# A change to a kernel

A Trainium2 kernel in Tile. Each change is traced through the code before it is run; then its result is given, and at the end why.

## The inputs

From the reference program:

~~~python
D_MODEL = 1024
BATCH = 1
SEQ = 1024
DEPTH = 1
N_MEM = 256
D_MIX = D_MODEL
ML_HEADS = 4
ML_DH = D_MIX // 2 // ML_HEADS
ML_W = ML_HEADS * ML_DH
ML_CHUNK = 64
CONV_W = 4
FX_HEADS = 8
FX_DH = (D_MIX - ML_W) // FX_HEADS
FX_W = FX_HEADS * FX_DH
Q_BLOCK = 128
X_HEADS = 4
X_DH = D_MODEL // X_HEADS
D_FF = 4 * D_MODEL
EPS = 1e-6
IN_SIZES = (2 * ML_W, ML_W, ML_W, ML_HEADS, ML_HEADS, FX_W, FX_W, FX_W, FX_HEADS)
IN_COLS = 4 * ML_W + 2 * ML_HEADS + 3 * FX_W + FX_HEADS
kernel_name = "hymba_mlstm_fox_hybrid"
_drawn_inputs = setup_inputs
def setup_inputs(seed: int = 0) -> dict:
    key = jax.random.key(seed)
    ks = jax.random.split(key, 24)
    f32 = jnp.float32
    def w(k, shape, fan_in):
        return jax.random.normal(k, shape, f32) * (fan_in ** -0.5)
    def gain(k, shape):
        return 1.0 + 0.1 * jax.random.normal(k, shape, f32)
    def small(k, shape):
        return 0.01 * jax.random.normal(k, shape, f32)
    return {
        "x": jax.random.normal(ks[0], (BATCH, SEQ, D_MODEL), f32),
        "mem": jax.random.normal(ks[1], (BATCH, N_MEM, D_MODEL), f32),
        "ln1": gain(ks[2], (DEPTH, D_MODEL)),
        "w_in": w(ks[3], (DEPTH, D_MODEL, IN_COLS), D_MODEL),
        "ml_conv_w": w(ks[4], (DEPTH, CONV_W, 2 * ML_W), CONV_W),
        "ml_conv_b": small(ks[5], (DEPTH, 2 * ML_W)),
        "ml_b_i": small(ks[6], (DEPTH, ML_HEADS)),
        "ml_b_f": 3.0 + 0.1 * jax.random.normal(ks[7], (DEPTH, ML_HEADS), f32),
        "ml_norm": gain(ks[8], (DEPTH, ML_W)),
        "fx_b_f": 3.0 + 0.1 * jax.random.normal(ks[9], (DEPTH, FX_HEADS), f32),
        "w_out": w(ks[10], (DEPTH, D_MIX, D_MODEL), D_MIX),
        "ln_x": gain(ks[11], (DEPTH, D_MODEL)),
        "ln_mem": gain(ks[12], (DEPTH, D_MODEL)),
        "w_xq": w(ks[13], (DEPTH, D_MODEL, D_MODEL), D_MODEL),
        "w_xkv": w(ks[14], (DEPTH, D_MODEL, 2 * D_MODEL), D_MODEL),
        "w_xo": w(ks[15], (DEPTH, D_MODEL, D_MODEL), D_MODEL),
        "ln2": gain(ks[16], (DEPTH, D_MODEL)),
        "w_ff1": w(ks[17], (DEPTH, D_MODEL, D_FF), D_MODEL),
        "w_ff2": w(ks[18], (DEPTH, D_FF, D_MODEL), D_FF),
        "ln_f": gain(ks[19], (D_MODEL,)),
    }
def setup_inputs(seed=0):
    import zlib
    import numpy as np
    out = dict(_drawn_inputs(seed))
    spreads = {}
    factors = {'ml_conv_b': 8.0,
     'ml_b_i': 64.0,
     'ml_b_f': 30.192,
     'fx_b_f': 31.696,
     'ln_x': 5.23,
     'ln_mem': 3.704}
    for name, (base, spread) in spreads.items():
        noise = np.random.default_rng([zlib.crc32(name.encode()), seed]).standard_normal(out[name].shape)
        drawn = base * np.exp(spread * noise) if base else spread * noise
        out[name] = __import__('jax').numpy.asarray(drawn.astype(out[name].dtype))
    for name, factor in factors.items():
        out[name] = (out[name] * factor).astype(out[name].dtype)
    return out
~~~

## The kernel

This version passes the check below.

~~~python
from contextlib import ExitStack
import numpy as np
import concourse.bass as bass
import concourse.tile as tile
from concourse import mybir
from concourse._compat import with_exitstack
F32 = mybir.dt.float32
F32R = mybir.dt.float32r
AF = mybir.ActivationFunctionType
ALU = mybir.AluOpType
PSUM = bass.MemoryType.PSUM
DRAM = bass.MemoryType.DRAM
P = 128
T = 1024
TH = 512
D = 1024
KT = D // P
NM = 256
MLH = 4
FXH = 8
FXD = 64
XH = 4
DFF = 4096
EPS = 1e-6
BIG = 1e30
def log1p_poly(degree=11):
    n = 400
    t = np.cos(np.pi * (np.arange(n) + 0.5) / n)
    x = (t + 1) / 2
    c = np.polynomial.chebyshev.Chebyshev.fit(x, np.log1p(x) / x, degree - 1, domain=[0, 1])
    return [float(v) for v in c.convert(kind=np.polynomial.Polynomial).coef[::-1]]
@with_exitstack
def hybrid_layer(ctx: ExitStack, tc: tile.TileContext, a: dict, out: bass.AP):
    nc = tc.nc
    v, s, g = nc.vector, nc.scalar, nc.gpsimd
    pool = ctx.enter_context(tc.tile_pool(name="sb", bufs=1))
    psum = ctx.enter_context(tc.tile_pool(name="ps", bufs=1, space=PSUM))
    dram = ctx.enter_context(tc.tile_pool(name="dr", bufs=1, space=DRAM))
    count = [0]
    def name(tag):
        count[0] += 1
        return f"{tag}_{count[0]}"
    def sb(tag, shape, bufs, dt=F32):
        return pool.tile(shape, dt, tag=tag, name=name(tag), bufs=bufs)
    def act(dt=F32R):
        return sb("act", [P, 8, TH], 6, dt)
    BUFS = dict(a=1, b=2, c=2, d=2, e=2, f=2, p=2, y=1)
    def w4(shape=(P, 1024), dt=F32):
        t = sb("w4", [P, 1024], 9, dt)[: shape[0]]
        return t.rearrange("p (a b) -> p a b", b=shape[2]) if len(shape) == 3 else t
    def z4():
        return sb("z4", [P, T + 3], 2)
    def w2(tag, n=512, dt=F32, p=P):
        return sb("r_" + tag, [P, 512], BUFS[tag], dt)[:p, :n]
    def col(tag, n=1, bufs=3):
        return sb("c_" + tag, [P, 8], bufs)[:, :n]
    def ps_tile(tag, bufs, width=512):
        return psum.tile([P, width], F32, tag=tag, name=name(tag), bufs=bufs)
    def sc():
        return ps_tile("sc", 2, 1024)
    def tp():
        return ps_tile("tp", 2)
    def ov_():
        return ps_tile("ov", 1)
    turn = [0]
    banks = ["mm", "tp", "tp"]
    def mm():
        turn[0] += 1
        tag = banks[turn[0] % len(banks)]
        return ps_tile(tag, 1 if tag == "mm" else 2)
    def const(n, shape, dt=F32):
        return pool.tile(shape, dt, tag=n, name=n, bufs=1)
    load = nc.sync.dma_start
    ones = const("ones", [P, 1])
    g.memset(ones, 1.0)
    ident = const("ident", [P, P])
    g.memset(ident, 1.0)
    g.affine_select(out=ident, in_=ident, pattern=[[-1, P]], compare_op=ALU.is_equal, fill=0.0, base=0, channel_multiplier=1)
    BF16 = mybir.dt.bfloat16
    identb = const("identb", [P, P], BF16)
    v.tensor_copy(identb, ident)
    causal = const("causal", [P, P], BF16)
    g.memset(causal, 0.0)
    g.affine_select(out=causal, in_=causal, pattern=[[-1, P]], compare_op=ALU.is_ge, fill=-BIG, base=0, channel_multiplier=1)
    half = const("half", [P, 8])
    g.memset(half, -0.5)
    vec = const("vec", [P, a["vec"].shape[1]])
    def split(hi, lo, src, scale=None):
        if scale is None:
            s.activation(hi, src, AF.Copy)
            v.tensor_tensor(out=lo, in0=src, in1=hi.bitcast(F32), op=ALU.subtract)
        else:
            s.activation(hi, src, AF.Copy, scale=scale)
            v.scalar_tensor_tensor(out=lo, in0=src, scalar=scale, in1=hi.bitcast(F32), op0=ALU.mult, op1=ALU.subtract)
    aid = [v]
    spare = {}
    def rotate(*tags):
        spare[tags] = spare.get(tags, -1) + 1
        return w2(tags[spare[tags] % len(tags)])
    def weights(src):
        raw = sb("wr", [P, 1024], 2)
        load(raw, src)
        hi = sb("wh", [P, 1024], 3, F32R)
        lo = sb("wl", [P, 1024], 3, F32R)
        s.activation(hi, raw, AF.Copy)
        aid[0].tensor_tensor(out=lo, in0=raw, in1=hi.bitcast(F32), op=ALU.subtract)
        return hi, lo
    def mm3(ps, w, x, first, last):
        nc.tensor.matmul(ps, w[1], x[0], start=first, stop=False)
        nc.tensor.matmul(ps, w[0], x[1], start=False, stop=False)
        nc.tensor.matmul(ps, w[0], x[0], start=False, stop=last)
    def both(pair, f):
        return f(pair[0]), f(pair[1])
    def rsqrt_cols(out_, sums, scale, n):
        var = col("var", n)
        v.tensor_scalar(out=var, in0=sums, scalar1=scale, scalar2=EPS, op0=ALU.mult, op1=ALU.add)
        y = col("y", n)
        g.tensor_tensor(out=y, in0=var, in1=half[:, :n], op=ALU.pow)
        t = col("t", n)
        v.tensor_tensor(out=t, in0=y, in1=y, op=ALU.mult)
        v.tensor_tensor(out=t, in0=t, in1=var, op=ALU.mult)
        v.tensor_scalar(out=t, in0=t, scalar1=-0.5, scalar2=1.5, op0=ALU.mult, op1=ALU.add)
        v.tensor_tensor(out=out_, in0=y, in1=t, op=ALU.mult)
    def spread(ps, cols, n):
        for t in range(n):
            nc.tensor.matmul(ps[:, t * P : (t + 1) * P], cols[:, t : t + 1].broadcast_to([P, P]), ident, start=True, stop=True)
    def sum_cols(ps, src, n):
        for t in range(n):
            nc.tensor.matmul(ps[:, t : t + 1], src[:, t * P : (t + 1) * P], ones, start=True, stop=True)
    def square_sum(acc, x, first):
        sq = acc if first else w2("c")
        s.activation(sq, x, AF.Square)
        if not first:
            v.tensor_tensor(out=acc, in0=sq, in1=acc, op=ALU.add)
    def rsqrt_row(acc, r, nt, parts=1):
        ps = ov_()
        for t in range(nt):
            for e in range(parts):
                at = (e * nt + t) * P
                nc.tensor.matmul(ps[:, t : t + 1], acc[:, at : at + P], ones, start=e == 0, stop=e == parts - 1)
        rsqrt_cols(r, ps[:, :nt], 1.0 / D, nt)
        rb = ov_()
        spread(rb, r, nt)
        return rb[:, : nt * P]
    def norm_spread(x):
        acc = w2("b")
        for k in range(KT):
            square_sum(acc, x[:, k], k == 0)
        return rsqrt_row(acc, col("r", 4), 4)
    def norm_split(x, gain, hi, lo):
        rb = norm_spread(x)
        for k in range(KT):
            h = w2("f")
            v.scalar_tensor_tensor(out=h, in0=x[:, k], scalar=vec[:, gain + k : gain + k + 1], in1=rb, op0=ALU.mult, op1=ALU.mult)
            split(hi[:, k], lo[:, k], h)
    row = const("row", [P, T])
    rcol = const("rcol", [P, 8])
    def proj(w, x, tiles, kn=KT, order=None, into=None):
        wv = both(w, lambda t: t.rearrange("p (k c) -> p k c", k=kn))
        for half, n in order or [(hf, n) for n in range(tiles) for hf in range(2)]:
            ps = mm() if into is None else into
            for k in range(kn):
                mm3(ps, both(wv, lambda t: t[:, k, n * P : (n + 1) * P]), both(x[half], lambda t: t[:, k]), k == 0, k == kn - 1)
            yield n, half, ps
    VEC = {}
    at = 0
    for n_, w_ in (("ln1", 8), ("ln_x", 8), ("ln_mem", 8), ("ln2", 8), ("ln_f", 8), ("conv_w", 32), ("conv_b", 8), ("ml_norm", 4), ("b_i", 1), ("b_f", 1)):
        VEC[n_] = at
        at += w_
    load(vec, a["vec"])
    kxd = dram.tile([XH, P, 2, 2, NM], F32, name="kxd")
    vxd = dram.tile([XH, P, 2, 2, NM], F32, name="vxd")
    hmd = dram.tile([P, 2, KT, NM], F32, name="hmd")
    row_m = const("row_m", [P, NM])
    rcol_m = const("rcol_m", [P, 2])
    def mem_prepare():
        acc = w2("b")
        for i in range(KT // 2):
            raw = w2("f")
            load(raw.rearrange("p (k c) -> p k c", k=2), a["mem"][:, 2 * i : 2 * i + 2])
            square_sum(acc, raw, i == 0)
            hi = w2("p", dt=F32R)
            for e in range(2):
                c = slice(e * NM, e * NM + NM)
                gain = vec[:, VEC["ln_mem"] + 2 * i + e :][:, 0:1]
                split(hi[:, c], raw[:, c].bitcast(F32R), raw[:, c], gain)
            for p_, t in enumerate((hi.bitcast(F32), raw)):
                load(hmd[:, p_, 2 * i : 2 * i + 2], t.rearrange("p (k c) -> p k c", k=2))
        s.activation(row_m, rsqrt_row(acc, rcol_m, 2, 2), AF.Copy)
    def mem_keys(hm, n):
        w = both(weights(a["w_xk"][n]), lambda t: t.rearrange("p (k c) -> p k c", k=KT))
        ps = mm()
        for k in range(KT):
            mm3(ps[:, :NM], both(w, lambda t: t[:, k]), (hm[:, 0, k], hm[:, 1, k]), k == 0, k == KT - 1)
        lo = w2("p", NM)
        with tc.high_priority():
            v.tensor_tensor(out=lo, in0=ps[:, :NM], in1=row_m, op=ALU.mult)
        hi = w2("p", NM, F32R)
        split(hi, lo.bitcast(F32R), lo)
        load(kxd[n // 2, :, 0, n % 2], hi.bitcast(F32))
        load(kxd[n // 2, :, 1, n % 2], lo)
    def mem_values(hm, hd):
        ws = [both(weights(a["w_xv"][hd, i]), lambda t: t.rearrange("p (k c) -> p k c", k=4)) for i in range(2)]
        for t in range(2):
            ps = mm()[:, :NM]
            for k in range(KT):
                x = (hm[:, 0, k, t * P : (t + 1) * P], hm[:, 1, k, t * P : (t + 1) * P])
                mm3(ps, x, both(ws[k // 4], lambda z: z[:, k % 4]), k == 0, k == KT - 1)
            o = w2("p", dt=F32R).rearrange("p (e c) -> p e c", e=2)
            with tc.high_priority():
                split(o[:, 0], o[:, 1], ps, rcol_m[:, t : t + 1])
            load(vxd[hd, :, :, t], o.bitcast(F32))
    wg_raw = z4()[:, : KT * 16].rearrange("p (k c) -> p k c", k=KT)
    load(wg_raw, a["w_gate"])
    xs = [act(F32), act(F32)]
    h = [(act(), act()), (act(), act())]
    for hf in range(2):
        for k in range(KT):
            load(xs[hf][:, k], a["x"][:, k, hf * TH : hf * TH + TH])
    for hf in range(2):
        acc = w2("b")
        for k in range(KT):
            split(h[hf][0][:, k], h[hf][1][:, k], xs[hf][:, k], vec[:, VEC["ln1"] + k :][:, 0:1])
            square_sum(acc, xs[hf][:, k], k == 0)
        s.activation(row[:, hf * TH : hf * TH + TH], rsqrt_row(acc, rcol[:, 4 * hf : 4 * hf + 4], 4), AF.Copy)
    GW = 12
    wg = w4((P, KT, P), F32R)
    g.memset(wg.bitcast(F32), 0.0)
    for src, dst in ((slice(0, 4), 0), (slice(4, 16), 64)):
        n_ = src.stop - src.start
        split(wg[:, :, dst : dst + n_], wg[:, :, dst + 32 : dst + 32 + n_], wg_raw[:, :, src])
    lf = w4((GW, T))
    ii = w4((GW, T))
    for hf in range(2):
        ps = mm()
        for k in range(KT):
            for p_ in (1, 0):
                nc.tensor.matmul(ps, wg[:, k], h[hf][p_][:, k], start=k == 0 and p_ == 1, stop=k == KT - 1 and p_ == 0)
        sl = slice(hf * TH, hf * TH + TH)
        for dst, q, b in ((ii, 0, "b_i"), (lf, 64, "b_f")):
            t = w2("c", p=GW)
            s.activation(t, ps[q + 32 : q + 32 + GW], AF.Copy)
            v.tensor_tensor(out=t, in0=ps[q : q + GW], in1=t, op=ALU.add)
            v.tensor_tensor(out=t, in0=t, in1=row[:GW, sl], op=ALU.mult)
            v.tensor_scalar(out=dst[:, sl], in0=t, scalar1=vec[0:GW, VEC[b] : VEC[b] + 1], scalar2=None, op0=ALU.add)
    e = w4((GW, T))
    s.activation(e, lf, AF.Abs)
    s.activation(e, e, AF.Exp, scale=-1.0)
    poly = log1p_poly()
    q = w4((GW, T))
    v.tensor_scalar(out=q, in0=e, scalar1=poly[0], scalar2=poly[1], op0=ALU.mult, op1=ALU.add)
    v.tensor_tensor(out=q, in0=q, in1=e, op=ALU.mult)
    for c in poly[2:]:
        v.scalar_tensor_tensor(out=q, in0=q, scalar=c, in1=e, op0=ALU.add, op1=ALU.mult)
    v.scalar_tensor_tensor(out=lf, in0=lf, scalar=0.0, in1=q, op0=ALU.min, op1=ALU.subtract)
    on = w4((GW, T))
    g.memset(on, 1.0)
    cum = e
    v.tensor_tensor_scan(out=cum, data0=on, data1=lf, initial=0.0, op0=ALU.mult, op1=ALU.add)
    rel = q
    v.tensor_tensor(out=rel, in0=ii, in1=cum, op=ALU.subtract)
    run = ii
    v.tensor_tensor_scan(out=run[0:MLH], data0=rel[0:MLH], data1=rel[0:MLH], initial=0.0, op0=ALU.max, op1=ALU.max)
    top = lf
    v.tensor_tensor(out=top[0:MLH], in0=cum[0:MLH], in1=run[0:MLH], op=ALU.add)
    neg = on
    v.tensor_scalar(out=neg[0:MLH], in0=run[0:MLH], scalar1=-1.0, scalar2=None, op0=ALU.mult)
    rows = dram.tile([MLH, T], F32, name="rows")
    load(rows, neg[0:MLH])
    gcol = const("gcol", [P, 8, MLH])
    emc = const("emc", [P, 8, MLH])
    for dst, src in ((gcol, rel), (emc, top)):
        tps = ov_()
        for j in range(8):
            nc.tensor.transpose(tps[:, j * MLH : (j + 1) * MLH], src[0:MLH, j * P : (j + 1) * P], ident[:MLH, :MLH])
        s.activation(dst.rearrange("p a b -> p (a b)"), tps[:, : 8 * MLH], AF.Copy if dst is gcol else AF.Exp, scale=1.0 if dst is gcol else -1.0)
    decay = dram.tile([2, 2, GW, T], F32, name="decay")
    cut = (w4(dt=F32R)[:GW], w4(dt=F32R)[:GW])
    for sign in range(2):
        split(cut[0], cut[1], cum, 1.0 - 2.0 * sign)
        for p_ in range(2):
            load(decay[sign, p_], cut[p_].bitcast(F32))
    def token_major(w_src, sink):
        for c in range(2):
            ws = [both(weights(w_src[c, i]), lambda t: t.rearrange("p (k c) -> p k c", k=4)) for i in range(2)]
            for t in range(8):
                hf, tt = divmod(t, 4)
                ps = mm()[:, 0:256]
                for k in range(KT):
                    x = both(h[hf], lambda z: z[:, k, tt * P : (tt + 1) * P])
                    mm3(ps, x, both(ws[k // 4], lambda z: z[:, k % 4]), k == 0, k == KT - 1)
                sink(t, c, ps)
    def conv_silu(n, hi, lo):
        w = weights(a["w_in"][n])
        z = z4()
        g.memset(z[:, 0:3], 0.0)
        for _, hf, ps in proj(w, h, 1):
            v.tensor_tensor(out=z[:, 3 + hf * TH : 3 + hf * TH + TH], in0=ps, in1=row[:, hf * TH : hf * TH + TH], op=ALU.mult)
        y = z4()[:, :T]
        cw = VEC["conv_w"] + 4 * n
        v.tensor_scalar(out=y, in0=z[:, 0:T], scalar1=vec[:, cw : cw + 1], scalar2=vec[:, VEC["conv_b"] + n : VEC["conv_b"] + n + 1], op0=ALU.mult, op1=ALU.add)
        for j in range(1, 4):
            v.scalar_tensor_tensor(out=y, in0=z[:, j : j + T], scalar=vec[:, cw + j : cw + j + 1], in1=y, op0=ALU.mult, op1=ALU.add)
        t = z[:, 0:T]
        s.activation(t, y, AF.Tanh, scale=0.5)
        v.scalar_tensor_tensor(out=y, in0=t, scalar=1.0, in1=y, op0=ALU.add, op1=ALU.mult)
        split(hi, lo, y, 0.5)
    mix = dram.tile([2, 2, P, KT, TH], F32, name="mix")
    mv = (act(), act())
    def mv_sink(t, c, ps):
        split(mv[0][:, t, c * 256 : c * 256 + 256], mv[1][:, t, c * 256 : c * 256 + 256], ps, rcol[:, t : t + 1])
    def ml_head(hd, q, k, og):
        fac = col("fac", 8)
        nums = []
        dens = col("dens", 8)
        sqs = col("sqs", 8)
        for hf in range(2):
            nmb = w2("a")
            load(nmb, rows[hd : hd + 1, hf * TH : hf * TH + TH].broadcast_to([P, TH]))
            num = ov_()
            acc = w2("b")
            last = 4 * hf + 3
            for j in range(last + 1):
                d0 = max(0, j - 4 * hf)
                c0 = min(d0 * P, 256)
                if j % 2 == 0:
                    spp = sc()
                sp = spp[:, j % 2 * 512 : j % 2 * 512 + 512]
                ks = both(k, lambda z: z[:, j * P : (j + 1) * P])
                mm3(sp[:, c0:], ks, both(q, lambda z: z[:, hf * TH + c0 : hf * TH + TH]), True, True)
                wt = acc if j == 0 else w2("c")
                s.activation(wt[:, c0:], nmb[:, c0:], AF.Exp, bias=gcol[:, j, hd : hd + 1])
                if j >= 4 * hf:
                    n_ = d0 * P + P - c0
                    g.affine_select(out=wt[:, c0 : c0 + n_], in_=wt[:, c0 : c0 + n_], pattern=[[1, n_]], compare_op=ALU.is_ge, fill=0.0, base=c0 - d0 * P, channel_multiplier=-1)
                v.scalar_tensor_tensor(out=wt[:, c0:], in0=sp[:, c0:], scalar=float(P) ** -0.5, in1=wt[:, c0:], op0=ALU.mult, op1=ALU.mult)
                wh, wl = w2("d", dt=F32R), w2("e", dt=F32R)
                split(wh[:, c0:], wl[:, c0:], wt[:, c0:])
                if j:
                    g.tensor_tensor(out=acc[:, c0:], in0=wt[:, c0:], in1=acc[:, c0:], op=ALU.add)
                mm3(num[:, c0:], both(mv, lambda z: z[:, j, hd * P : (hd + 1) * P]), (wh[:, c0:], wl[:, c0:]), j == 0, j == last)
            nsb = w2("f")
            s.activation(nsb, num, AF.Copy)
            sq = w2("c")
            s.activation(sq, num, AF.Square)
            ps = sc()
            sum_cols(ps[:, 0:4], acc, 4)
            sum_cols(ps[:, 4:8], sq, 4)
            s.activation(dens[:, 4 * hf : 4 * hf + 4], ps[:, 0:4], AF.Abs)
            v.tensor_copy(sqs[:, 4 * hf : 4 * hf + 4], ps[:, 4:8])
            nums.append(nsb)
        v.tensor_tensor(out=dens, in0=dens, in1=emc[:, :, hd], op=ALU.max)
        rd = col("rd", 8)
        v.reciprocal(rd, dens)
        v.tensor_tensor(out=sqs, in0=sqs, in1=rd, op=ALU.mult)
        v.tensor_tensor(out=sqs, in0=sqs, in1=rd, op=ALU.mult)
        rsqrt_cols(fac, sqs, 1.0 / P, 8)
        v.tensor_tensor(out=fac, in0=fac, in1=rd, op=ALU.mult)
        for hf in range(2):
            fb = sc()[:, :TH]
            spread(fb, fac[:, 4 * hf : 4 * hf + 4], 4)
            y = nums[hf]
            v.scalar_tensor_tensor(out=y, in0=y, scalar=vec[:, VEC["ml_norm"] + hd : VEC["ml_norm"] + hd + 1], in1=fb, op0=ALU.mult, op1=ALU.mult)
            v.scalar_tensor_tensor(out=y, in0=og[:, hf * TH : hf * TH + TH], scalar=1.0, in1=y, op0=ALU.add, op1=ALU.mult)
            yh, yl = w2("y", dt=F32R), y.bitcast(F32R)
            split(yh, yl, y, 0.5)
            load(mix[hf, 0, :, hd], yh.bitcast(F32))
            load(mix[hf, 1, :, hd], yl.bitcast(F32))
    fqk = dram.tile([2, 2, 4, P, T], F32, name="fqk")
    def fx_project(which, n):
        w = weights(a["w_in"][12 + 4 * which + n])
        for _, hf, ps in proj(w, h, 1):
            lo = w2("p")
            v.scalar_tensor_tensor(out=lo, in0=ps, scalar=1.0 if which else FXD ** -0.5, in1=row[:, hf * TH : hf * TH + TH], op0=ALU.mult, op1=ALU.mult)
            hi = w2("p", dt=F32R)
            split(hi, lo.bitcast(F32R), lo)
            load(fqk[which, 0, n, :, hf * TH : hf * TH + TH], hi.bitcast(F32))
            load(fqk[which, 1, n, :, hf * TH : hf * TH + TH], lo)
    fvd = dram.tile([8, P, 2, 512], F32, name="fvd")
    def fv_sink(t, c, ps):
        o = w2("p", dt=F32R).rearrange("p (h c) -> p h c", h=4)
        split(o[:, :, 0:FXD], o[:, :, FXD:], ps.rearrange("p (h c) -> p h c", h=4), rcol[:, t : t + 1])
        load(fvd[t, :, c], o.rearrange("p h c -> p (h c)").bitcast(F32))
    def ml_project(hd):
        q = (w4(dt=F32R), w4(dt=F32R))
        k = (w4(dt=F32R), w4(dt=F32R))
        conv_silu(hd, *q)
        conv_silu(MLH + hd, *k)
        og = w4()
        for _, hf, ps in proj(weights(a["w_in"][8 + hd]), h, 1):
            o = og[:, hf * TH : hf * TH + TH]
            v.tensor_tensor(out=o, in0=ps, in1=row[:, hf * TH : hf * TH + TH], op=ALU.mult)
            s.activation(o, o, AF.Tanh, scale=0.5)
        return q, k, og
    token_major(a["w_mv"], mv_sink)
    mem_prepare()
    ready = ml_project(0)
    for hd in range(MLH):
        ml_head(hd, *ready)
        if hd < MLH - 1:
            ready = ml_project(hd + 1)
        else:
            token_major(a["w_fv"], fv_sink)
        fx_project(0, hd)
        fx_project(1, hd)
    fv = []
    for t in range(8):
        o = w4(dt=F32R)
        load(o.bitcast(F32), fvd[t].rearrange("p a b -> p (a b)"))
        fv.append(o.rearrange("p (h c) -> p h c", h=FXH))
    stacks = []
    for _ in range(2):
        t = act().rearrange("p a b -> p (a b)").rearrange("p (i c) -> p i c", i=4)
        g.memset(t[0:FXD, 2:4].bitcast(F32), 0.0)
        g.memset(t[32:34, 2].bitcast(F32), 1.0)
        g.memset(t[0:2, 3].bitcast(F32), 1.0)
        stacks.append(t)
    def fx_load(hd):
        n, e = divmod(hd, 2)
        hs = stacks[hd % 2]
        rng = slice(e * FXD, e * FXD + FXD)
        lo_, up = slice(0, FXD), slice(FXD, P)
        for rows_, i, which, part in ((lo_, 0, 0, 0), (up, 0, 0, 1), (lo_, 1, 1, 0), (up, 1, 1, 0), (up, 2, 0, 0), (up, 3, 1, 1)):
            load(hs[rows_, i].bitcast(F32), fqk[which, part, n, rng, :])
        for at_, i, sign in ((0, 2, 0), (32, 3, 1)):
            load(hs[at_ : at_ + 2, i].bitcast(F32), decay[sign, :, MLH + hd, :])
    def fx_scores(hd, hf):
        qs, kh, qs2, kl = (stacks[hd % 2][:, i] for i in range(4))
        pt = act(F32).rearrange("p a b -> p (a b)").rearrange("p (i c) -> p i c", i=4)
        for d in range(4):
            i = 4 * hf + d
            wid = (i + 1) * P
            it = slice(i * P, (i + 1) * P)
            mx, den, rden = col("mx"), col("den"), col("rden")
            sp = sc()
            for c0 in range(0, wid, 512):
                c1 = min(c0 + 512, wid)
                c2 = max(c1, c0 + 256)
                nc.tensor.matmul(sp[:, c0:c2], qs2[:, it], kl[:, c0:c2], start=True, stop=False)
                nc.tensor.matmul(sp[:, c0:c2], qs[:, it], kh[:, c0:c2], start=False, stop=c1 < wid)
            nc.tensor.matmul(sp[:, wid - P : wid], identb, causal, start=False, stop=True)
            v.tensor_reduce(out=mx, in_=sp[:, :wid], axis=mybir.AxisListType.X, op=ALU.max, negate=True)
            s.activation(pt[:, d, :wid], sp[:, :wid], AF.Exp, bias=mx, accum_out=den)
            v.reciprocal(rden, den)
            g.tensor_scalar(out=pt[:, d, :wid], in0=pt[:, d, :wid], scalar1=rden, scalar2=1.0, op0=ALU.mult, op1=ALU.mult)
        return pt
    def fx_values(hd, hf, pt, om):
        rng = slice(hd % 2 * FXD, hd % 2 * FXD + FXD)
        last = 4 * hf + 3
        ov = ov_()
        for j in range(last + 1):
            d0 = max(0, j - 4 * hf)
            c0 = min(d0 * P, 256)
            ps = tp()
            for d in range(d0, 4):
                nc.tensor.transpose(ps[:, d * P : (d + 1) * P], pt[:, d, j * P : (j + 1) * P], ident)
            ph, pl = w2("d", dt=F32R), w2("e", dt=F32R)
            if d0 == 3:
                g.memset(ph[:, 256:384].bitcast(F32), 0.0)
                g.memset(pl[:, 256:384].bitcast(F32), 0.0)
            split(ph[:, d0 * P :], pl[:, d0 * P :], ps[:, d0 * P :])
            vt = fv[j][:, hd]
            nc.tensor.matmul(ov[:, c0:], vt, pl[:, c0:], start=j == 0, stop=False)
            nc.tensor.matmul(ov[:, c0:], vt, ph[:, c0:], start=False, stop=j == last)
        t = w2("c")
        s.activation(t[0:FXD], ov[FXD:], AF.Copy)
        v.tensor_tensor(out=om[hf][rng], in0=ov[0:FXD], in1=t[0:FXD], op=ALU.add)
    x1d = dram.tile([2, P, KT, TH], F32, name="x1d")
    def mix_load(k0, hf):
        t = act().rearrange("p (e k) c -> p e k c", e=2)
        for p_ in range(2):
            load(t[:, p_].bitcast(F32), mix[hf, p_, :, k0 : k0 + 4])
        return t[:, 0], t[:, 1]
    def out_proj(part, src, hf, sink):
        for c in range(4):
            w = both(weights(a["w_out"][part, c]), lambda t: t.rearrange("p (k c) -> p k c", k=4))
            for e in range(2):
                ps = mm()
                for k in range(4):
                    mm3(ps, both(w, lambda t: t[:, k, e * P : (e + 1) * P]), both(src, lambda t: t[:, k]), k == 0, k == 3)
                sink(2 * c + e, hf, ps)
    def half_sink(n, hf, ps):
        t = rotate("p", "a")
        load(t, a["x"][:, n, hf * TH : hf * TH + TH])
        with tc.high_priority():
            v.tensor_tensor(out=t, in0=ps, in1=t, op=ALU.add)
        load(x1d[hf, :, n], t)
    hm = act().rearrange("p a b -> p (a b)").rearrange("p (e k c) -> p e k c", e=2, k=KT)
    load(hm.bitcast(F32), hmd)
    mix_ml = [mix_load(0, 0)]
    banks[:] = ["mm"]
    fx_load(0)
    fx_load(1)
    MIXB = (6, 0)
    groups = [(hd, hf) for hd in range(FXH) for hf in range(2)]
    pts = {groups[0]: fx_scores(*groups[0])}
    for at, (hd, hf) in enumerate(groups):
        if at + 1 < len(groups):
            pts[groups[at + 1]] = fx_scores(*groups[at + 1])
        if hf and hd + 2 < FXH:
            fx_load(hd + 2)
        if (hd, hf) == MIXB:
            mix_ml.append(mix_load(0, 1))
        if hd % 2 == 0 and hf == 0:
            om = [w2("f"), w2("f")]
        fx_values(hd, hf, pts.pop((hd, hf)), om)
        if hd % 2:
            hi, lo = w2("y", dt=F32R), om[hf].bitcast(F32R)
            split(hi, lo, om[hf])
            load(mix[hf, 0, :, MLH + hd // 2], hi.bitcast(F32))
            load(mix[hf, 1, :, MLH + hd // 2], lo.bitcast(F32))
    aid[0] = g
    for n in range(8):
        mem_keys(hm, n)
    for n in range(XH):
        mem_values(hm, n)
    out_proj(0, mix_ml[0], 0, half_sink)
    out_proj(0, mix_ml[1], 1, half_sink)
    aid[0] = v
    banks[:] = ["mm", "tp", "tp"]
    mix_fx = [mix_load(MLH, hf) for hf in range(2)]
    h2 = []
    for hf in range(2):
        hi, lo = act(), act()
        acc = w2("b")
        def full_sink(n, hf, ps):
            t = rotate("p", "d", "e")
            load(t, x1d[hf, :, n])
            v.tensor_tensor(out=t, in0=ps, in1=t, op=ALU.add)
            load(x1d[hf, :, n], t)
            split(hi[:, n], lo[:, n], t, vec[:, VEC["ln_x"] + n :][:, 0:1])
            square_sum(acc, t, n == 0)
        out_proj(1, mix_fx[hf], hf, full_sink)
        s.activation(row[:, hf * TH : hf * TH + TH], rsqrt_row(acc, col("r", 4), 4), AF.Copy)
        h2.append((hi, lo))
    def cross_head(hd, hf, oh, ol):
        kx, vx = w4(dt=F32R), w4(dt=F32R)
        load(kx.bitcast(F32), kxd[hd].rearrange("p e k c -> p (e k c)"))
        load(vx.bitcast(F32), vxd[hd].rearrange("p e m c -> p (e m c)"))
        kx, vx = (t.rearrange("p (e k c) -> p e k c", e=2, k=2) for t in (kx, vx))
        vx_parts = (vx[:, 0], vx[:, 1])
        q = []
        qp = sc()
        for kk in range(2):
            t = w4(dt=F32R).rearrange("p (e c) -> p e c", e=2)
            for _, _, ps in proj(weights(a["w_xq"][2 * hd + kk]), h2, 1, order=[(hf, 0)], into=qp[:, kk * TH : kk * TH + TH]):
                qf = w2("f")
                v.scalar_tensor_tensor(out=qf, in0=ps, scalar=1.0 / 16.0, in1=row[:, hf * TH : hf * TH + TH], op0=ALU.mult, op1=ALU.mult)
                split(t[:, 0], t[:, 1], qf)
            q.append((t[:, 0], t[:, 1]))
        pts = [(w2("d", dt=F32R), w2("e", dt=F32R)) for _ in range(2)]
        pr = z4()[:, :T].rearrange("p (i c) -> p i c", i=4)
        den, rden, mxc = col("den", 4), col("rden", 4), col("mx", 4)
        sp = sc().rearrange("p (i c) -> p i c", i=4)
        for i in range(4):
            for kk in range(2):
                mm3(sp[:, i], both(q[kk], lambda z: z[:, i * P : (i + 1) * P]), (kx[:, 0, kk], kx[:, 1, kk]), kk == 0, kk == 1)
        v.tensor_reduce(out=mxc, in_=sp, axis=mybir.AxisListType.X, op=ALU.max, negate=True)
        for i in range(4):
            s.activation(pr[:, i], sp[:, i], AF.Exp, bias=mxc[:, i : i + 1], accum_out=den[:, i : i + 1])
        v.reciprocal(rden, den)
        for i in range(4):
            g.tensor_scalar(out=pr[:, i], in0=pr[:, i], scalar1=rden[:, i : i + 1], scalar2=1.0, op0=ALU.mult, op1=ALU.mult)
        for m in range(2):
            ps = tp()
            for i in range(4):
                nc.tensor.transpose(ps[:, i * P : (i + 1) * P], pr[:, i, m * P : (m + 1) * P], ident)
            split(*pts[m], ps)
        for kk in range(2):
            n = 2 * hd + kk
            ov = ov_()
            for m in range(2):
                mm3(ov, both(vx_parts, lambda z: z[:, m, kk * P : (kk + 1) * P]), pts[m], m == 0, m == 1)
            split(oh[:, n], ol[:, n], ov)
    os_ = []
    for hf in range(2):
        oh, ol = act(), act()
        for hd in range(XH):
            cross_head(hd, hf, oh, ol)
        os_.append((oh, ol))
    x2, h3 = [], []
    banks[:] = ["mm", "tp", "tp"]
    for hf in range(2):
        y = act(F32)
        for n in range(KT):
            for _, _, ps in proj(weights(a["w_xo"][n]), os_, 1, order=[(hf, 0)]):
                t = rotate("p", "y", "a")
                load(t, x1d[hf, :, n])
                v.tensor_tensor(out=y[:, n], in0=ps, in1=t, op=ALU.add)
        hi, lo = act(), act()
        norm_split(y, VEC["ln2"], hi, lo)
        h3.append((hi, lo))
        x2.append(y)
    NB = 8
    def ff_up(b):
        us = [(w4(dt=F32R), w4(dt=F32R)) for _ in range(4)]
        ws = {}
        order = [(n, hf) for n in range(4) for hf in range(2)]
        if b == 0:
            order = [(n, hf) for hf in range(2) for n in range(3)] + order[6:]
        for n, hf in order:
            if n not in ws:
                ws[n] = weights(a["w_ff1"][4 * b + n])
            for _, _, ps in proj(ws[n], h3, 1, order=[(hf, 0)]):
                sl = slice(hf * TH, hf * TH + TH)
                r = w2("b")
                s.activation(r, ps, AF.Relu)
                v.tensor_tensor(out=r, in0=r, in1=r, op=ALU.mult)
                split(us[n][0][:, sl], us[n][1][:, sl], r)
        return us
    def ff_down(b, us, halves):
        order = [(n, hf) for n in range(KT) for hf in halves]
        at = None
        for n, hf in order:
            if at != n // 2:
                at = n // 2
                w = both(weights(a["w_ff2"][b, at]), lambda t: t.rearrange("p (k c) -> p k c", k=4))
            ps = mm()
            for k in range(4):
                mm3(ps, both(w, lambda t: t[:, k, (n % 2) * P : (n % 2 + 1) * P]), both(us[k], lambda t: t[:, hf * TH : hf * TH + TH]), k == 0, k == 3)
            v.tensor_tensor(out=x2[hf][:, n], in0=ps, in1=x2[hf][:, n], op=ALU.add)
    for b in range(NB - 1):
        ff_down(b, ff_up(b), (0, 1))
    us = ff_up(NB - 1)
    for hf in range(2):
        ff_down(NB - 1, us, (hf,))
        sl = slice(hf * TH, hf * TH + TH)
        s.activation(row[:, sl], norm_spread(x2[hf]), AF.Copy)
    for hf in range(2):
        sl = slice(hf * TH, hf * TH + TH)
        for k in range(KT):
            y = x2[hf][:, k]
            v.scalar_tensor_tensor(out=y, in0=y, scalar=vec[:, VEC["ln_f"] + k : VEC["ln_f"] + k + 1], in1=row[:, sl], op0=ALU.mult, op1=ALU.mult)
            load(out[:, k, sl], y)
def _layout(i):
    f = lambda n: np.asarray(i[n])
    fm = lambda x: np.ascontiguousarray(x.T.reshape(8, 128, -1).transpose(1, 0, 2))
    vc = lambda x: x.reshape(-1, 128).T
    w_in = f("w_in")[0]
    o = np.cumsum([0, 1024, 512, 512, 4, 4, 512, 512, 512, 8])
    part = lambda n: w_in[:, o[n] : o[n + 1]]
    stat = lambda w, c=128: np.ascontiguousarray(w.reshape(w.shape[0] // 128, 128, w.shape[1] // c, c).transpose(2, 1, 0, 3)).reshape(w.shape[1] // c, 128, -1)
    mov = lambda w: np.ascontiguousarray(w.reshape(2, 4, 128, -1, 256).transpose(3, 0, 2, 1, 4)).reshape(-1, 2, 128, 1024)
    pad = lambda x: np.pad(x, (0, 128 - x.size))[:, None]
    vec = np.concatenate(
        [vc(f(n).reshape(-1)) for n in ("ln1", "ln_x", "ln_mem", "ln2", "ln_f")]
        + [f("ml_conv_w")[0].reshape(4, 8, 128).transpose(2, 1, 0).reshape(128, 32)]
        + [vc(f("ml_conv_b")[0]), vc(f("ml_norm")[0]), pad(f("ml_b_i")[0]), pad(np.concatenate([f("ml_b_f")[0], f("fx_b_f")[0]]))],
        axis=1,
    )
    xkv = f("w_xkv")[0]
    return {
        "x": fm(f("x")[0]),
        "mem": fm(f("mem")[0]),
        "vec": np.ascontiguousarray(vec),
        "w_gate": np.ascontiguousarray(np.concatenate([part(3), part(4), part(8)], axis=1).reshape(8, 128, 16).transpose(1, 0, 2)),
        "w_in": np.concatenate([stat(part(n)) for n in (0, 2, 5, 6)]),
        "w_mv": mov(part(1)),
        "w_fv": mov(part(7)),
        "w_out": np.stack([stat(f("w_out")[0][512 * e : 512 * e + 512], 256) for e in range(2)]),
        "w_xq": stat(f("w_xq")[0]),
        "w_xk": stat(np.ascontiguousarray(xkv[:, :1024])),
        "w_xv": mov(xkv[:, 1024:]),
        "w_xo": stat(f("w_xo")[0]),
        "w_ff1": stat(f("w_ff1")[0]),
        "w_ff2": np.stack([stat(f("w_ff2")[0][512 * b : 512 * b + 512], 256) for b in range(8)]),
    }
def kernel(**inputs):
    import concourse.bacc as _bacc
    from concourse.bass_utils import run_bass_kernel_spmd as _run
    arrays = _layout(inputs)
    nc = _bacc.Bacc("TRN2", target_bir_lowering=False, num_devices=1)
    aps = {n: nc.dram_tensor(n, x.shape, mybir.dt.from_np(x.dtype), kind="ExternalInput").ap() for n, x in arrays.items()}
    out = nc.dram_tensor("out", [P, KT, T], F32, kind="ExternalOutput").ap()
    with tile.TileContext(nc, schedule_with_timeline_sim=True) as tc:
        hybrid_layer(tc, aps, out)
    r = _run(nc, [arrays], core_ids=[0])
    y = r.results[0]["out"]
    return np.ascontiguousarray(y.transpose(2, 1, 0)).reshape(1, T, D)
~~~

## The check

Each version is built for the chip and then run in the instruction-level simulator with its race detector on. The run must end, and the outputs must be finite and agree with the reference within bounds. A version can fail by a data race, a semaphore race, a deadlock, NaN or inf, wrong values, a read of memory that it has not written, or a refusal by the build. The simulator fills memory that was never written with NaN and refuses most reads of bytes that still belong to an earlier tile. Tile gives a tile its slot at its first write; tiles of one tag take their slots in the order in which the code first writes them, while other ready work may be reordered; a deadlock over slots is found when the kernel is built.

## Change 1, to the kernel above

~~~diff
--- before.py
+++ after.py
@@ -98,8 +98,12 @@
         spare[tags] = spare.get(tags, -1) + 1
         return w2(tags[spare[tags] % len(tags)])
     def weights(src):
+        return weight_parts(weight_load(src))
+    def weight_load(src):
         raw = sb("wr", [P, 1024], 2)
         load(raw, src)
+        return raw
+    def weight_parts(raw):
         hi = sb("wh", [P, 1024], 3, F32R)
         lo = sb("wl", [P, 1024], 3, F32R)
         s.activation(hi, raw, AF.Copy)
@@ -210,19 +214,40 @@
             with tc.high_priority():
                 split(o[:, 0], o[:, 1], ps, rcol_m[:, t : t + 1])
             load(vxd[hd, :, :, t], o.bitcast(F32))
+    xs = [act(F32), act(F32)]
+    h = [(act(), act()), (act(), act())]
+    mv = (act(), act())
+    def mv_sink(t, c, ps):
+        split(mv[0][:, t, c * 256 : c * 256 + 256], mv[1][:, t, c * 256 : c * 256 + 256], ps, rcol[:, t : t + 1])
+    def load_x(hf, i):
+        for k in range(4 * i, 4 * i + 4):
+            load(xs[hf][:, k], a["x"][:, k, hf * TH : hf * TH + TH])
+    raws = []
+    for i in range(2):
+        raws.append(weight_load(a["w_mv"][0, i]))
+        load_x(0, i)
+    for i in range(2):
+        load_x(1, i)
     wg_raw = z4()[:, : KT * 16].rearrange("p (k c) -> p k c", k=KT)
     load(wg_raw, a["w_gate"])
-    xs = [act(F32), act(F32)]
-    h = [(act(), act()), (act(), act())]
-    for hf in range(2):
-        for k in range(KT):
-            load(xs[hf][:, k], a["x"][:, k, hf * TH : hf * TH + TH])
+    ws = []
     for hf in range(2):
         acc = w2("b")
+        tiles = [mm()[:, 0:256], mm()[:, 0:256], mm()[:, 0:256], sc()[:, 0:256]]
+        for i in range(2):
+            for k in range(4 * i, 4 * i + 4):
+                split(h[hf][0][:, k], h[hf][1][:, k], xs[hf][:, k], vec[:, VEC["ln1"] + k :][:, 0:1])
+            if hf == 0:
+                ws.append(both(weight_parts(raws[i]), lambda t: t.rearrange("p (k c) -> p k c", k=4)))
+            for t in range(4):
+                for k in range(4 * i, 4 * i + 4):
+                    x = both(h[hf], lambda z: z[:, k, t * P : (t + 1) * P])
+                    mm3(tiles[t], x, both(ws[i], lambda z: z[:, k % 4]), k == 0, k == KT - 1)
         for k in range(KT):
-            split(h[hf][0][:, k], h[hf][1][:, k], xs[hf][:, k], vec[:, VEC["ln1"] + k :][:, 0:1])
             square_sum(acc, xs[hf][:, k], k == 0)
         s.activation(row[:, hf * TH : hf * TH + TH], rsqrt_row(acc, rcol[:, 4 * hf : 4 * hf + 4], 4), AF.Copy)
+        for t in range(4):
+            mv_sink(4 * hf + t, 0, tiles[t])
     GW = 12
     wg = w4((P, KT, P), F32R)
     g.memset(wg.bitcast(F32), 0.0)
@@ -280,8 +305,8 @@
         split(cut[0], cut[1], cum, 1.0 - 2.0 * sign)
         for p_ in range(2):
             load(decay[sign, p_], cut[p_].bitcast(F32))
-    def token_major(w_src, sink):
-        for c in range(2):
+    def token_major(w_src, sink, cs=(0, 1)):
+        for c in cs:
             ws = [both(weights(w_src[c, i]), lambda t: t.rearrange("p (k c) -> p k c", k=4)) for i in range(2)]
             for t in range(8):
                 hf, tt = divmod(t, 4)
@@ -306,9 +331,6 @@
         v.scalar_tensor_tensor(out=y, in0=t, scalar=1.0, in1=y, op0=ALU.add, op1=ALU.mult)
         split(hi, lo, y, 0.5)
     mix = dram.tile([2, 2, P, KT, TH], F32, name="mix")
-    mv = (act(), act())
-    def mv_sink(t, c, ps):
-        split(mv[0][:, t, c * 256 : c * 256 + 256], mv[1][:, t, c * 256 : c * 256 + 256], ps, rcol[:, t : t + 1])
     def ml_head(hd, q, k, og):
         fac = col("fac", 8)
         nums = []
@@ -392,7 +414,7 @@
             v.tensor_tensor(out=o, in0=ps, in1=row[:, hf * TH : hf * TH + TH], op=ALU.mult)
             s.activation(o, o, AF.Tanh, scale=0.5)
         return q, k, og
-    token_major(a["w_mv"], mv_sink)
+    token_major(a["w_mv"], mv_sink, (1,))
     mem_prepare()
     ready = ml_project(0)
     for hd in range(MLH):
~~~

### Trace

1. The hunks in order.
   - `weights` becomes `weight_parts(weight_load(src))`; tags `wr` (2), `wh` (3), `wl` (3).
   - `xs`, `h` and `mv` are made together, and `mv_sink` moves up. Loads are reordered: `w_mv[0, i]` goes into `wr`, and `x` into `xs`.
   - The ln1 loop takes four PSUM tiles per half (three `mm()`, one `sc()`). It runs column block 0 of the mLSTM value product there, then calls `mv_sink(4 * hf + t, 0, tiles[t])` inside the same half.
   - `token_major` gains `cs`.
   - The old `mv` definition goes.
   - The later call passes `(1,)`.

2. Weight split. `weight_load` writes `raw` by DMA, and `weight_parts` reads it through ScalarE and then `aid[0]`, which is VectorE in this loop. `raws` holds two `wr` tiles of two slots, both written before any other `wr` tile. `ws` keeps two of three `wh` and `wl` slots through both halves. No other `weights` call stands before the end of hf=1, so demand is 2 of 3. This closes.

3. Loads of x. `load_x(hf, i)` covers k = 4i..4i+3. Four calls cover hf 0 and 1 with k 0..7, so every `xs` block is written before its `split`. `vec` is loaded earlier in the code, and `load` exists before the new functions. This closes.

4. PSUM tiles. `turn` starts at 0, and this loop makes the first `mm()` calls. They give turn 1 -> `tp`, 2 -> `tp`, 3 -> `mm`, plus one `sc` of two. In hf=1, turns 4, 5, 6 again give `tp`, `tp`, `mm`, which need the hf=0 tiles evacuated by the sinks. Those sinks precede the hf=1 matmuls in the code and need `rcol`, which `rsqrt_row` fills using tag `ov` alone. Banks: `sc` 2x2, `tp` 2, `ov` 1, `mm` 1, total 8, unchanged. No PSUM cycle here.

5. Accumulation flags. For each t, `first` is k == 0, and `last` is k == 7. Between i=0 and i=1 each group stays open, but the four tiles sit in four different banks. The Trainium skill's PSUM page says a first matmul's clear covers only the bank it writes, so no group clears another's bits. The `rsqrt_row` sums go to `ov`, another bank. Values hold.

6. Operands. `x` is [128, 128] as stationary and `ws[i]` with k % 4 is [128, 256] as moving; the output is [128, 256] fp32, 1 KiB within a bank. `rcol[:, t : t + 1]` in `mv_sink` gets index 4 * hf + t, which for hf=0 is 0..3, written by `rsqrt_row(acc, rcol[:, 0:4], 4)` just before. For hf=1 it is 4..7. Column block 0 comes from here, block 1 from `token_major(..., (1,))`, so all of `mv` is written before `ml_head`.

7. Tag `act`: `sb("act", [P, 8, TH], 6, dt)`, six slots. Previously `mv` was first written in `token_major`, after both halves had ended and both `xs` tiles were dead. Is it still so? The first writes in the new code order are:
   - `xs[0]` (load_x(0, 0)): slot 1.
   - `xs[1]` (load_x(1, 0)): slot 2.
   - `h[0][0]` and `h[0][1]` (split at hf=0, k=0): slots 3 and 4.
   - `mv[0]` and `mv[1]` (mv_sink(0, 0, tiles[0]), end of hf=0): slots 5 and 6.
   - `h[1][0]` and `h[1][1]` (split at hf=1, k=0): the seventh and eighth.

8. Who can give slots back by then? `xs[0]` is last read by `square_sum` and the splits of hf=0, so its slot goes to `h[1][0]`. `h[0]` is read by the gate matmuls, `token_major` and every `ml_project`, all later. `mv` still awaits its hf=1 and c=1 writes and is read in `ml_head`. That leaves `xs[1]` for `h[1][1]`.

9. Can `xs[1]` be released before `h[1][1]` is first written? The first write of `h[1][1]` is `v.tensor_tensor(out=lo, in0=src, ...)` or, as a gain is passed here, `v.scalar_tensor_tensor(out=lo, in0=src, ...)` with `src` = `xs[1][:, 0]`. That instruction is itself a reader of `xs[1]`, as are the splits for k = 1..7. The release of `xs[1]` depends on all its accessors, so it waits for this write, while this write waits for the slot. Live tiles at that point: `xs[1]`, `h[0]` x2, `mv` x2, `h[1]` x2, seven in six slots.

10. Could reordering help? If `h[1]` took its slots before `mv`, then `h[1]` would fill slots 5 and 6, and `mv` would follow into those of `xs[0]` and `xs[1]`. But tiles of one tag are first written in code order, and the code writes `mv` in the hf=0 trip, before the hf=1 splits. Creation order, where `h` stands before `mv`, does not matter because a slot is given at first write. The cycle of step 9 stands.

11. Remaining places. `token_major` has the default `cs=(0, 1)`, so the `w_fv` call still does both blocks. `mem_prepare` uses tags `b`, `f`, `p` and is unaffected. The lambdas over k and t are evaluated at once within `both`. Nothing here fails earlier.

12. Weighing. Arithmetic, PSUM banks and weight slots hold. The `act` tag needs seven simultaneous tiles from six slots, and the only candidate for release is read by the very write that waits for it. This is certain on every allowed schedule and would be met while the kernel is built, before any value is computed. The forecast is a slot deadlock.

Verdict before the run: it deadlocks (chance of passing: 3 in 100).

### Result

The version deadlocked.

~~~text
DeadlockException: Deadlock detected!
Tile wr_108_947 (needed by I-948, InstDMACopy from kernel.py::104) is waiting for a slot of tag 'wr' of pool 'sb' (bufs=2); all of that tag's slots are held by wr_101_878, wr_69_587.
Tile wh_70_589 (needed by I-591, InstActivation from kernel.py::109) is waiting for a slot of tag 'wh' of pool 'sb' (bufs=3); all of that tag's slots are held by wh_17_129, wh_19_189, wh_67_583.
Tile act_6_91 (needed by I-297, InstTensorScalarPtr from kernel.py::94) is waiting for a slot of tag 'act' of pool 'sb' (bufs=6); all of that tag's slots are held by act_2_87, act_3_88, act_4_89, act_5_90, act_7_92, act_8_93.
Tile r_f_89_844 (needed by I-845, InstDMACopy from kernel.py::184) is waiting for a slot of tag 'r_f' of pool 'sb' (bufs=2); all of that tag's slots are held by r_f_83_820, r_f_86_832.
If the tiles on a line above must be live at the same time, raise bufs= for their tag or give some of them another tag.
  line 697, in kernel: with tile.TileContext(nc, schedule_with_timeline_sim=True) as tc:
~~~

## Trying a fix

Steps 7 to 9 found it. `act_6` is `h[1][1]`, whose first write is I-297; the six holders are `xs[1]` (`act_2`), `h[0]` (`act_3`, `act_4`), `h[1][0]` (`act_5`) and `mv` (`act_7`, `act_8`). The `wr`, `wh` and `r_f` lines likely follow.

~~~diff
--- before.py
+++ after.py
@@ -234,5 +234,4 @@
     for hf in range(2):
         acc = w2("b")
-        tiles = [mm()[:, 0:256], mm()[:, 0:256], mm()[:, 0:256], sc()[:, 0:256]]
         for i in range(2):
             for k in range(4 * i, 4 * i + 4):
@@ -240,13 +239,18 @@
             if hf == 0:
                 ws.append(both(weight_parts(raws[i]), lambda t: t.rearrange("p (k c) -> p k c", k=4)))
+        for k in range(KT):
+            square_sum(acc, xs[hf][:, k], k == 0)
+        if hf == 1:
+            for t in range(4):
+                mv_sink(t, 0, tiles[t])
+        tiles = [mm()[:, 0:256], mm()[:, 0:256], mm()[:, 0:256], sc()[:, 0:256]]
+        for i in range(2):
             for t in range(4):
                 for k in range(4 * i, 4 * i + 4):
                     x = both(h[hf], lambda z: z[:, k, t * P : (t + 1) * P])
                     mm3(tiles[t], x, both(ws[i], lambda z: z[:, k % 4]), k == 0, k == KT - 1)
-        for k in range(KT):
-            square_sum(acc, xs[hf][:, k], k == 0)
         s.activation(row[:, hf * TH : hf * TH + TH], rsqrt_row(acc, rcol[:, 4 * hf : 4 * hf + 4], 4), AF.Copy)
-        for t in range(4):
-            mv_sink(4 * hf + t, 0, tiles[t])
+    for t in range(4):
+        mv_sink(4 + t, 0, tiles[t])
     GW = 12
     wg = w4((P, KT, P), F32R)
~~~

The first writes of `act` become `xs`, `h[0]`, `h[1]`, then `mv`. Every split and square of `xs[1]` precedes the first sink, so both `xs` slots are free for `mv` and six slots suffice. The four hf=0 PSUM tiles live longer, but their sinks still precede the hf=1 matmuls in the code, and `ov` stays separate. Values are unchanged. The remaining risk is a slot cycle further on that the first one hid. Chance of passing: 90 in 100.

The patched version passed the check.

The run confirms that the first-write order `xs`, `h[0]`, `h[1]`, `mv` fits six slots, and that no later slot cycle was hidden; the patched version was not run on a chip. The patch cures the fault. It gives up part of the overlap: three of the four hf=1 product tiles reuse `tp` and `mm` slots, so they wait for hf=0 sinks that need all of `xs[1]` read. The hf=0 product still follows its own blocks.

## Why change 1 failed

The deciding rule comes from the stated check: a tile takes its slot at its first write, and tiles of one tag are first written in code order. A write that needs a slot cannot be served by a tile which that same write reads. Before the change `mv` was first written in `token_major`, after both `xs` tiles had been read for the last time, so the six slots of `act` were enough.

On a chip. The build stops while the instructions are being ordered, so no program exists and nothing reaches a chip.

The trace in hindsight. The forecast was right, and by the real cause; steps 7 to 9 decided it. One slip is found, without effect on the verdict: step 11 gives `mem_prepare` the tags `b`, `f` and `p`, but `square_sum` also takes `c`, and `rsqrt_row` takes `ov` and column tags. The result bears out step 10: no reordering put `h[1]` before `mv`. Step 4's finding that PSUM tags form no cycle agrees with the message, which names no PSUM tag. The patched version keeps the same four tiles per half, though it drains those of hf=0 later.

To carry over. When a change writes a long-lived tile earlier, list the first writes of its tag in the new code order and count live tiles against `bufs`. Check whether a slot that must be released belongs to a tile that the waiting write itself reads, or to one with another use that can only come after that write.
